# A change to a kernel

A Trainium2 kernel in Tile. Each change is traced through the code before it is run; then its result is given, and at the end why.

## The inputs

From the reference program:

~~~python
D_MODEL = 1024
BATCH = 1
SEQ = 512
DEPTH = 2
WINDOWS = (128, 512, 2048)
DILATIONS = (1, 4, 16)
N_GROUPS = 3
HEADS_PER_GROUP = 8
HEAD_DIM = 128
N_ATTN_HEADS = N_GROUPS * HEADS_PER_GROUP
ATTN_OUT_WIDTH = HEADS_PER_GROUP * HEAD_DIM
QKV_WIDTH = N_GROUPS * 3 * HEADS_PER_GROUP * HEAD_DIM
NUM_BUCKETS = 32
MAX_DISTANCE = 2048
LRU_WIDTH = D_MODEL
LRU_BLOCKS = 4
LRU_BLOCK_WIDTH = LRU_WIDTH // LRU_BLOCKS
LRU_CONV_WIDTH = 4
LRU_C = 8.0
D_FF = 3 * D_MODEL
FFN_CONV_WIDTH = 3
RMS_EPS = 1e-6
NEG_INF = -1e30
N_ATTN_LAYERS = (DEPTH + 1) // 2
N_LRU_LAYERS = DEPTH // 2
kernel_name = "hybrid_dilated_attn_rglru_convffn"
_drawn_inputs = setup_inputs
def setup_inputs(seed: int = 0) -> dict:
    key = jax.random.key(seed)
    ks = jax.random.split(key, 32)
    f32 = jnp.float32
    nrm = lambda k, shape, s: jax.random.normal(k, shape, f32) * s
    gain = lambda k: 1.0 + 0.05 * jax.random.normal(k, (DEPTH, D_MODEL), f32)
    a_target = jax.random.uniform(ks[20], (N_LRU_LAYERS, LRU_WIDTH), f32, 0.9, 0.999)
    p = a_target ** (1.0 / LRU_C)
    lam = jnp.log(p) - jnp.log1p(-p)
    return {
        "x": nrm(ks[0], (BATCH, SEQ, D_MODEL), 1.0),
        "norm_mix_pre": gain(ks[1]),
        "norm_mix_post": gain(ks[2]),
        "norm_ffn_pre": gain(ks[3]),
        "norm_ffn_post": gain(ks[4]),
        "rel_bias": nrm(ks[5], (NUM_BUCKETS, N_ATTN_HEADS), 0.5),
        "attn_w_qkv": nrm(ks[6], (N_ATTN_LAYERS, D_MODEL, QKV_WIDTH), D_MODEL ** -0.5),
        "attn_w_o": nrm(ks[7], (N_ATTN_LAYERS, ATTN_OUT_WIDTH, D_MODEL), ATTN_OUT_WIDTH ** -0.5),
        "lru_w_in": nrm(ks[8], (N_LRU_LAYERS, D_MODEL, 2 * LRU_WIDTH), D_MODEL ** -0.5),
        "lru_conv_w": nrm(ks[9], (N_LRU_LAYERS, LRU_CONV_WIDTH, LRU_WIDTH), LRU_CONV_WIDTH ** -0.5),
        "lru_conv_b": nrm(ks[10], (N_LRU_LAYERS, LRU_WIDTH), 0.02),
        "lru_ga_w": nrm(ks[11], (N_LRU_LAYERS, LRU_BLOCKS, LRU_BLOCK_WIDTH, LRU_BLOCK_WIDTH), LRU_BLOCK_WIDTH ** -0.5),
        "lru_ga_b": nrm(ks[12], (N_LRU_LAYERS, LRU_BLOCKS, LRU_BLOCK_WIDTH), 0.02),
        "lru_gx_w": nrm(ks[13], (N_LRU_LAYERS, LRU_BLOCKS, LRU_BLOCK_WIDTH, LRU_BLOCK_WIDTH), LRU_BLOCK_WIDTH ** -0.5),
        "lru_gx_b": nrm(ks[14], (N_LRU_LAYERS, LRU_BLOCKS, LRU_BLOCK_WIDTH), 0.02),
        "lru_lambda": lam,
        "lru_w_out": nrm(ks[15], (N_LRU_LAYERS, LRU_WIDTH, D_MODEL), LRU_WIDTH ** -0.5),
        "ffn_w_up": nrm(ks[16], (DEPTH, D_MODEL, 2 * D_FF), D_MODEL ** -0.5),
        "ffn_conv_w": nrm(ks[17], (DEPTH, FFN_CONV_WIDTH, 2 * D_FF), FFN_CONV_WIDTH ** -0.5),
        "ffn_conv_b": nrm(ks[18], (DEPTH, 2 * D_FF), 0.02),
        "ffn_w_down": nrm(ks[19], (DEPTH, D_FF, D_MODEL), D_FF ** -0.5),
    }
def setup_inputs(seed=0):
    import zlib
    import numpy as np
    out = dict(_drawn_inputs(seed))
    spreads = {}
    factors = {'lru_ga_b': 28.589, 'lru_gx_b': 8.0}
    for name, (base, spread) in spreads.items():
        noise = np.random.default_rng([zlib.crc32(name.encode()), seed]).standard_normal(out[name].shape)
        drawn = base * np.exp(spread * noise) if base else spread * noise
        out[name] = __import__('jax').numpy.asarray(drawn.astype(out[name].dtype))
    for name, factor in factors.items():
        out[name] = (out[name] * factor).astype(out[name].dtype)
    return out
~~~

## The kernel

This version passes the check below. Parts that the changes do not touch are left out, as marked.

~~~python
import math
from contextlib import ExitStack
import numpy as np
import concourse.bass as bass
import concourse.tile as tile
from concourse import mybir
from concourse.masks import make_identity
from concourse._compat import with_exitstack
F32 = mybir.dt.float32
F32R = mybir.dt.float32r
I32 = mybir.dt.int32
AF = mybir.ActivationFunctionType
ALU = mybir.AluOpType
AX = mybir.AxisListType
P = 128
S = 512
D = 1024
KD = D // P
HEADS = 8
HD = 128
D_FF = 3 * D
EPS = 1e-6
NEG = -1e30
BUCKETS = 32
MAX_DISTANCE = 2048
SCALE = HD**-0.5
TOE = 384
W_UNITS = 8
RAW_BUFS = 3
GEN_BUFS = 28
TOE_BUFS = 2
CP_PAD = 8
WARM = 14
SHORT_ORDER = [
    ([0, 1], [0, 1, 2]), ([0], [3]), ([2, 3], [0]), ([1], [3]), ([2, 3], [1]), ([2], [2, 3]), ([3], [2, 3]),
]
def _bucket(dist):
    max_exact = BUCKETS // 2
    d = np.maximum(dist, 1).astype(np.float64)
    large = max_exact + (
        np.log(d / max_exact) / np.log(MAX_DISTANCE / max_exact) * (BUCKETS - max_exact)
    ).astype(np.int32)
    large = np.minimum(large, BUCKETS - 1)
    return np.where(dist < max_exact, dist, large).astype(np.int32)
# ... lines 45 to 48 left out
    rows = [
        np.where((n0 >= 0) & (n0 <= 128), _bucket(np.clip(n0, 0, 128)), BUCKETS),
        np.where((n1 >= 0) & (n1 <= 127), _bucket(np.clip(n1, 0, 127) * 4), BUCKETS),
        np.where((n1 >= 0) & (n1 <= 127) & (n1 % 4 == 0), _bucket(np.clip(n1, 0, 127) // 4 * 16), BUCKETS),
    ]
# ... lines 54 to 60 left out
    block = (p[:, None] // 32 == np.arange(4)[None, :]).astype(np.float32)
# ... lines 62 to 93 left out
):
    nc = tc.nc
    ctx.enter_context(tc.manual_schedule())
    cp = ctx.enter_context(tc.tile_pool(name="cp", bufs=1))
    twice = cp.tile([P, CP_PAD], F32, tag="pad", name="pad")
    htp = ctx.enter_context(tc.tile_pool(name="htp", bufs=1))
    wp = ctx.enter_context(tc.tile_pool(name="wp", bufs=W_UNITS))
    gp = ctx.enter_context(tc.tile_pool(name="gp", bufs=GEN_BUFS))
    sp = ctx.enter_context(tc.tile_pool(name="sp", bufs=8))
    pp = ctx.enter_context(tc.tile_pool(name="pp", bufs=8, space=bass.MemoryType.PSUM))
    dp = ctx.enter_context(tc.tile_pool(name="dp", bufs=1, space=bass.MemoryType.DRAM))
    uid = [0]
    def nm(s):
        uid[0] += 1
        return f"{s}{uid[0]}"
    def gen(dt=F32, s="g"):
        return gp.tile([P, 512], dt, tag="g", name=nm(s))
    def psum(s="ps"):
        return pp.tile([P, 512], F32, tag="ps", name=nm(s))
    def small(cols, s="s"):
        return sp.tile([P, cols], F32, tag=f"s{cols}", name=nm(s))
    mm = nc.tensor.matmul
    ident = cp.tile([P, P], F32, tag="ident", name="ident")
    make_identity(nc, ident)
    x_sb = cp.tile([P, 4, D], F32, tag="x_sb", name="x_sb")
    def gain(src, layer, eng=nc.gpsimd):
        g = cp.tile([P, D], F32, tag="gain", name=nm("gain"), bufs=2)
        row = src[layer]
        eng.dma_start(g, bass.AP(tensor=row.tensor, offset=row.offset, ap=[[0, P], [1, D]]))
        return g
    def split(hi, lo, raw):
        nc.scalar.activation(hi, raw, AF.Copy)
        nc.vector.tensor_tensor(lo, raw, hi.bitcast(F32), op=ALU.subtract)
    plan = []
    state = {"dma": 0, "cv": 0, "live": 0, "next": 0, "hold": False}
    raws, units, pieces = {}, {}, []
    sides, first_tiles = [], []
    def parts_of(kind, raw):
        if kind == "feat":
            return [raw[:, :, m * P : (m + 1) * P] for m in range(2)]
        if kind == "value":
            return [raw[:, 2 * i : 2 * i + 2, :] for i in range(2)]
        if kind == "rows":
            return [raw[:, i : i + 1, :] for i in range(2)]
        return [raw]
    def pump(limit=2):
        for _ in range(limit):
            i = state["cv"]
            if not pieces and i < state["dma"]:
                pieces.extend((i, j, u) for j, u in enumerate(parts_of(plan[i][0], raws.pop(i))))
                state["cv"] += 1
            if pieces and state["live"] < W_UNITS:
                i, j, raw = pieces.pop(0)
                hi, lo = (
                    wp.tile([P] + list(raw.shape[1:]), F32R, tag=t, name=nm("w" + t)) for t in ("hi", "lo")
                )
                h = raw.shape[1] // 2
                cuts = [(slice(None), slice(0, h)), (slice(None), slice(h, 2 * h))]
                if raw.shape[1] == 1:
                    cuts = [(slice(None), slice(0, 1), slice(n, n + 512)) for n in (0, 512)]
                for c in cuts:
                    split(hi[c], lo[c], raw[c])
                units[i, j] = (hi, lo)
                state["live"] += 1
            while not pieces and state["dma"] < len(plan) and state["dma"] - state["cv"] < RAW_BUFS:
                load()
    def load():
        i = state["dma"]
        kind, kd, cols, srcs = plan[i]
        raw = wp.tile([P, kd, cols], F32, tag="raw", name=nm("raw"), bufs=RAW_BUFS)
        at = 0
        for src, n in srcs:
            if i < 2:
                for k in (0, 2):
                    nc.sync.dma_start(raw[:, k : k + 2, :], src[:, k : k + 2, :])
            else:
                nc.sync.dma_start(raw[:, :, at : at + n] if kind == "value" else raw[:, at : at + n, :], src)
            at += n
        raws[i] = raw
        state["dma"] += 1
    def chunk():
        i = state["next"]
        state["next"] += 1
        return i
    def take(i, j):
        while (i, j) not in units:
            before = state["live"]
            pump(1)
            assert before != state["live"]
        return units[i, j]
    def done(n=1):
        state["live"] -= n
    def side(steps, delay=1):
        sides.append([delay, steps])
    def tick():
        for s in list(sides):
            s[0] -= 1
            if s[0] <= 0:
                try:
                    s[0] = next(s[1])
                except StopIteration:
                    sides.remove(s)
        if not state["hold"]:
            pump(1 if state["live"] >= W_UNITS - 2 else 2)
    def drain():
        while sides:
            tick()
    def w_cols(w, c0):
        plan.append(("feat", KD, 256, [(w[:, c0 : c0 + 256].rearrange("(k p) c -> p k c", p=P), KD)]))
    def w_value(w, *cuts):
        for i in range(2):
            rows = w[i * 512 : (i + 1) * 512, :]
            plan.append(
                ("value", 4, 512, [(rows[:, c0 : c0 + n].rearrange("(k p) c -> p k c", p=P), n) for c0, n in cuts])
            )
    def w_rows(w, r0):
        plan.append(("rows", 2, D, [(w[r0 : r0 + 256, :].rearrange("(k p) c -> p k c", p=P), 2)]))
    PASSES = [(0, 0), (0, 1), (1, 0)]
    def mm3(dst, l, r, start, stop):
        for n, (a, b) in enumerate(PASSES):
            mm(dst, l[a], r[b], start=start and n == 0, stop=stop and n == 2)
    def rms(parts, before=None, after=None):
        ss, b, v, y, q = small(2), small(1), small(1), small(1), small(1)
        for i, h in enumerate(parts):
# ... lines 218 to 231 left out
    def root_table():
        one = small(1)
        nc.scalar.activation(one, ident[:, 0:1], AF.Sqrt)
    def halves(ap):
        return [ap[:, 0:512], ap[:, 512:1024]]
    def new_hT():
        return tuple(htp.tile([P, KD, S], F32R, tag=f"hT{i}", name=nm(f"hT{i}")) for i in range(2))
    def prenorm(t, hT, g, wait):
        xh, gh = halves(x_sb[:, t, :]), halves(g)
        xs = [gen(s="xs") for _ in range(2)]
        def gained(i):
            nc.vector.tensor_tensor(xs[i], xh[i], gh[i], op=ALU.mult)
        y, q = rms(xh, lambda: gained(0), lambda: gained(1))
        for i in range(2):
            nc.vector.tensor_scalar(xs[i], xs[i], y, q, op0=ALU.mult, op1=ALU.mult)
        yield wait
        transposed(t, xs, hT)
    def transposed(t, xs, hT, parts=(0, 1)):
        for i in parts:
            ps = psum("tr")
# ... lines 252 to 256 left out
            nc.scalar.activation(hi, ps3, AF.Copy)
            nc.vector.tensor_tensor(lo, ps3, hi.bitcast(F32), op=ALU.subtract)
    def first_norm(tiles, g):
        n = len(tiles)
        ss, b, v, y, q = (small(2)[:, :n] for _ in range(5))
        s1 = small(2)[:, :n]
        xs = {t: [gen(s="xs") for _ in range(2)] for t in tiles}
        for j, t in enumerate(tiles):
            for i, h in enumerate(halves(x_sb[:, t, :])):
                acc = (ss, s1)[i][:, j : j + 1]
                junk = gen(s="junk")
                if t == 0 and i:
                    nc.vector.tensor_tensor_reduce(
                        junk, h, h, scale=1.0, scalar=0.0, op0=ALU.mult, op1=ALU.add, accum_out=acc
                    )
                else:
                    nc.scalar.activation(junk, h, AF.Square, accum_out=acc)
        nc.vector.tensor_scalar(b, ss, -0.5 / D, -0.5 * EPS, op0=ALU.mult, op1=ALU.add)
        yield xs
        nc.vector.scalar_tensor_tensor(v, s1, -0.5 / D, b, op0=ALU.mult, op1=ALU.add)
        nc.scalar.activation(y, v, AF.Sqrt, scale=-2.0)
        nc.vector.reciprocal(y, y)
        if n == 1:
            nc.vector.scalar_tensor_tensor(q, y, v, y, op0=ALU.mult, op1=ALU.mult)
        else:
            nc.vector.tensor_tensor(q, y, v, op=ALU.mult)
            nc.vector.tensor_tensor(q, q, y, op=ALU.mult)
        nc.vector.scalar_tensor_tensor(y, q, 1.5, y, op0=ALU.add, op1=ALU.mult)
        for j, t in enumerate(tiles):
            for i, h in enumerate(halves(x_sb[:, t, :])):
                nc.vector.scalar_tensor_tensor(
                    xs[t][i], h, y[:, j : j + 1], halves(g)[i], op0=ALU.mult, op1=ALU.mult
                )
        yield xs
    def postnorm(t, banks, g, final):
        xh, gh = halves(x_sb[:, t, :]), halves(g)
        u = [gen(s="post") for _ in range(2)]
        def gained(i):
            nc.vector.tensor_tensor(u[i], banks[i], gh[i], op=ALU.mult)
        y, q = rms(banks, lambda: gained(0), lambda: gained(1))
        nc.vector.tensor_tensor(y, y, q, op=ALU.mult)
        for i in range(2):
            nc.vector.scalar_tensor_tensor(xh[i], u[i], y, xh[i], op0=ALU.mult, op1=ALU.add)
            if final:
                nc.sync.dma_start(out[0, t * P : (t + 1) * P, i * 512 : (i + 1) * 512], xh[i])
    def norms(t, banks, post_g, pre_g, hT):
        state["hold"] = t >= 2
        postnorm(t, banks, post_g, hT is None)
        if hT is not None:
            yield from prenorm(t, hT, pre_g, 3 if t == 3 else 4)
        if t == 3:
            state["hold"] = False
    def feat(W, hT, dst, n0, n1):
        for k in range(KD):
            mm3(
                dst[:, n0:n1],
                [w[:, k, :] for w in W],
                [h[:, k, n0:n1] for h in hT],
                k == 0,
                k == KD - 1,
            )
    def feat_tiles(n, hT, sink, halves=False):
        if halves:
            ids = [chunk() for _ in range(n)]
            W = {}
            banks = [psum() for _ in range(2 * n)]
            for hf in range(2):
                for j in range(2 * n):
                    if not hf:
                        W[j] = take(ids[j // 2], j % 2)
                    feat(W[j], hT, banks[j], hf * 256, hf * 256 + 256)
                    if hf:
                        done()
                        sink(j, banks[j])
                    tick()
            return
        for c in range(n):
            i = chunk()
            for m in range(2):
                ps = psum()
                feat(take(i, m), hT, ps, 0, S)
                done()
                sink(2 * c + m, ps)
                tick()
    def rows_proj(nchunks, act, order, post, pre):
        A = {}
        seq = []
        for _, cs in order:
            seq += [k for c in cs for k in (2 * c, 2 * c + 1) if k not in seq]
        def prep(n):
            for k in seq[:n]:
                if k not in A:
                    A[k] = act(k)
        def run():
            return rows_run(nchunks, A, prep, seq, order, post, pre)
        return prep, run
    def rows_run(nchunks, A, prep, seq, order, post, pre):
        post_g = gain(*post)
        pre_g, hT = (gain(*pre), new_hT()) if pre is not None else (None, None)
        W, banks = {}, {}
        left = {}
        uses = {k: 8 for k in range(2 * nchunks)}
        root_table()
        for tiles, chunks in order:
            for c in chunks:
                if c not in W:
                    i = chunk()
                    W[c] = (i, 0), (i, 1)
                last = len(tiles) == 1
                if last:
                    prep(seq.index(2 * c) + 4)
                    loop = [[(tiles[0], i, kk) for i in range(2) for kk in range(2)]]
                else:
                    loop = [[(t, i, kk) for t in tiles for i in range(2)] for kk in range(2)]
                for n, part in enumerate(loop):
                    prep(seq.index(2 * c + n) + 3)
                    for t, i, kk in part:
                        k = 2 * c + kk
                        if t not in banks:
                            banks[t] = [psum("acc"), psum("acc")]
                            left[t] = [2 * nchunks, 2 * nchunks]
                        mm3(
                            banks[t][i],
                            [a[:, t * P : (t + 1) * P] for a in A[k]],
                            [v[:, 0, i * 512 : (i + 1) * 512] for v in take(*W[c][kk])],
                            left[t][i] == 2 * nchunks,
                            left[t][i] == 1,
                        )
                        left[t][i] -= 1
                        uses[k] -= 1
                        if not uses[k]:
                            done()
                    for t in tiles:
                        if left[t] == [0, 0]:
                            side(norms(t, banks[t], post_g, pre_g, hT))
                    tick()
        return hT
    def act_split(srcs):
        def f(k):
            hi, lo = gen(F32R, "ahi"), gen(F32R, "alo")
            split(hi, lo, srcs[k])
            return hi, lo
        return f
    def columns(parts):
        n = sum(c for _, c in parts)
        st = gen(s="st")
        at = 0
        for src, c in parts:
            nc.gpsimd.dma_start(st[at : at + c, :P], src)
            at += c
        ps = psum("cols")
        nc.tensor.transpose(ps[:, :n], st[:n, :P], ident[:n, :n])
        res = cp.tile([P, n], F32, tag=f"cols{n}", name=nm("cols"), bufs=4 if n == 96 else 1)
        nc.vector.tensor_copy(res, ps[:, :n])
        return res
    ffn_cols, lru_cols = {}, []
    def feature_columns():
# ... lines 414 to 421 left out
        c8 = cp.tile([P, 8], F32, tag="c8", name="c8")
# ... lines 423 to 438 left out
        for layer in range(2):
# ... lines 440 to 443 left out
            yield 1
    def ffn(layer, hT, post, pre):
        ca, cc = ffn_cols[layer]
        def conv(ps, j):
# ... lines 448 to 456 left out
        gv = []
        def sink(b, ps, j):
            m = b % 2
            if b < 2:
                u = conv(ps, 2 * j + m)
                nc.scalar.activation(u, u, AF.Gelu_apprx_tanh)
                gv.append(u)
            else:
                u = conv(ps, 24 + 2 * j + m)
                nc.vector.tensor_tensor(gv[2 * j + m], gv[2 * j + m], u, op=ALU.mult)
        order = [([0, 1, 2, 3], range(9)), ([0], range(9, 12)), ([1], range(9, 12))]
        order += [([2, 3], [9]), ([2], [10, 11]), ([3], [10, 11])]
        prep, run = rows_proj(12, act_split(gv), order, post, pre)
# ... lines 470 to 474 left out
    def attention(hT, post, pre):
        e_sb = gen(s="e")
        back = cp.tile([P, P], F32, tag="back", name="back")
        res2 = cp.tile([P, 8], F32, tag="res", name="res")
        res, block = res2[:, 0:4], res2[:, 4:8]
        rowv = [dp.tile([8, TOE], F32, name=f"rowv{g}") for g in range(3)]
        skew = [dp.tile([8, P, TOE], F32, name=f"skew{g}") for g in range(3)]
        def biases():
            rb = cp.tile([BUCKETS + 1, 24], F32, tag="rb", name="rb")
            nc.gpsimd.memset(rb, NEG)
            nc.gpsimd.dma_start(rb[:BUCKETS, :], rel_bias)
            ohs = [gen(s="oh") for _ in range(3)]
            for g in range(3):
                nc.gpsimd.dma_start(ohs[g][: BUCKETS + 1, :TOE], c_onehot[:, g, :])
            yield 1
            for g in range(3):
                bv = gen(s="bv")
                ps = psum("bv")
                mm(ps[:8, :TOE], rb[:, g * 8 : (g + 1) * 8], ohs[g][: BUCKETS + 1, :TOE], start=True, stop=True)
                nc.vector.tensor_copy(bv[:8, :TOE], ps[:8, :TOE])
                nc.gpsimd.dma_start(rowv[g], bv[:8, :TOE])
                nc.gpsimd.dma_start(
                    skew[g],
                    bass.AP(tensor=rowv[g].tensor, offset=rowv[g].offset, ap=[[TOE, 8], [0, P], [1, TOE]]),
                )
                yield 3
            nc.gpsimd.dma_start(e_sb, c_e.rearrange("p a u -> p (a u)"))
            nc.gpsimd.dma_start(back, c_back)
            nc.gpsimd.dma_start(res2, c_res)
            yield 1
            yield from feature_columns()
        def toeplitz(dst, g, h, n):
            o = skew[g].offset + h * P * TOE + 127
            nc.gpsimd.dma_start(dst, bass.AP(tensor=skew[g].tensor, offset=o, ap=[[TOE - 1, P], [1, n]]))
        vrows = []
        st0 = cp.tile([P, 4, 2, 8], F32, tag="st0", name="st0")
        o0 = []
        def qk(ps, scale, permute):
            o = gen(s="qk")
            dst = o.rearrange("p (r u) -> p r u", r=4) if permute else o
            src = ps.rearrange("p (u r) -> p r u", r=4) if permute else ps
            if scale is not None:
                nc.scalar.activation(dst, src, AF.Copy, scale=scale)
            else:
                nc.vector.tensor_copy(dst, src)
            return o
        def values(vs, permute, midway=None):
            if permute:
                vd = dp.tile([S, 512], F32, name=f"vrows{len(vrows)}")
                vrows.append(vd)
            ids = [chunk(), chunk()]
            banks = {}
            begin = first_tiles[0] if first_tiles else None
            for t in range(4):
                if begin and t < 2:
                    begin(t)
                banks[t] = psum("v")
                for u in range(4):
                    W = take(ids[u // 2], u % 2)
                    steps = [(k, a, b) for k in (2 * u, 2 * u + 1) for a, b in PASSES]
                    if begin and t == 0:
                        steps.sort(key=lambda s: PASSES.index(s[1:]))
                    for k, a, b in steps:
                        mm(
                            banks[t],
                            hT[a][:, k, t * P : (t + 1) * P],
                            W[b][:, k % 2, :],
                            start=(k, a, b) == (0, 0, 0),
                            stop=(k, a, b) == (KD - 1, 1, 0),
                        )
                    if t == 3 and u % 2:
                        done(2)
                if begin and t == 0:
                    continue
                if begin and t == 1:
                    begin(2)
                for u in (0, 1) if begin and t == 1 else (t,):
                    o = gen(s="v")
                    nc.scalar.activation(o, banks[u], AF.Copy)
                    if permute:
                        nc.sync.dma_start(vd[u * P : (u + 1) * P, :], o)
                    else:
                        vs.append(o)
                if t == 3 and permute:
                    by_residue(vd, vs)
                if midway and t == 1:
                    midway()
                tick()
        def by_residue(vd, vs):
            for r in range(4):
                o = gen(s="vp")
                nc.sync.dma_start(o, vd.rearrange("(u r) c -> r u c", r=4)[r])
                vs.append(o)
        def qk_sink(q, k, permute):
            def f(b, ps):
                (q if b % 4 < 2 else k).append(qk(ps, SCALE if b % 4 < 2 else None, permute))
            return f
        def vtile(vs, t, part):
            return vs[t][:, part * P : (part + 1) * P]
        def scores(dst, ps, bias, mx):
            nc.vector.tensor_tensor_reduce(
                dst, ps, bias, scale=1.0, scalar=3 * NEG, op0=ALU.add, op1=ALU.max, accum_out=mx
            )
        def local(h, hh, q, k, v):
            T = gp.tile([P, 256], F32, tag="toe", name=nm("toe"), bufs=TOE_BUFS)
            toeplitz(T, 0, h, 256)
            L = [gen(s="L") for _ in range(2)]
# ... lines 582 to 618 left out
            for a in range(4):
                js = [1] if a == 0 else [0, 1]
                for j in js:
                    mm(po[:, a * P : (a + 1) * P], pts[a, j], vtile(v, a - 1 + j, h % 4), start=j == js[0], stop=j == 1)
            o = gen(s="o0")
            nc.scalar.activation(o, po, AF.Copy)
            o0.append(o)
        def strided(h, hh, qks, v):
            st1 = st1_box[0]
            mx = small(12)
            Ls = []
            for gi, (q, k) in enumerate(qks):
                T = gp.tile([P, 256], F32, tag="toe", name=nm("toe"), bufs=TOE_BUFS)
                toeplitz(T[:, :P], gi + 1, h, P)
                ps = psum("S")
                for r in range(4):
                    c = slice(r * P, (r + 1) * P)
                    mm(ps[:, c], q[hh][:, c], k[hh][:, c], start=True, stop=True)
                L = gen(s="L")
                for r in range(4):
                    c = slice(r * P, (r + 1) * P)
                    scores(L[:, c], ps[:, c], T[:, :P], mx[:, 4 * gi + r : 4 * gi + r + 1])
                Ls.append(L)
            M, nM, c0, den, s12 = small(4), small(4), small(4), small(4), small(8)
            nc.vector.tensor_tensor(M, mx[:, 0:4], mx[:, 4:8], op=ALU.max)
            nc.vector.tensor_tensor(M, M, st1[:, 0, h, :], op=ALU.max)
            nc.vector.tensor_scalar(nM, M, -1.0, None, op0=ALU.mult)
            nc.vector.tensor_tensor(c0, st1[:, 0, h, :], M, op=ALU.subtract)
            nc.scalar.activation(c0, c0, AF.Exp)
            for gi, L in enumerate(Ls):
                for r in range(4):
                    c = slice(r * P, (r + 1) * P)
# ... lines 651 to 683 left out
                res.unsqueeze(1).to_broadcast([P, 4, 4]), op=ALU.mult,
            )
            nc.vector.tensor_reduce(cn, cm.rearrange("p (a r) -> p a r", a=4), axis=AX.X, op=ALU.add)
            o3 = o0[h].rearrange("p (a c) -> p a c", a=4)
            nc.vector.tensor_tensor(o3, o3, cn.unsqueeze(2).to_broadcast([P, 4, P]), op=ALU.mult)
            yield 4
            po = psum("O")
            for r in range(4):
                c = slice(r * P, (r + 1) * P)
                for gi in range(2):
                    mm(po[:, c], vtile(v, r, 2 * gi + hh), pts[gi][:, c], start=gi == 0, stop=gi == 1)
            pt0 = psum("OT")
            for a in range(4):
                c = slice(a * P, (a + 1) * P)
                nc.tensor.transpose(pt0[:, c], o0[h][:, c], ident)
            o = gen(s="oT")
            nc.scalar.activation(o.rearrange("p (u r) -> p r u", r=4), po.rearrange("p (r u) -> p r u", r=4), AF.Copy)
            nc.vector.tensor_tensor(o, o, pt0, op=ALU.add)
            oT[h] = o
        st1_box, oT = [], {}
        def regroup():
            sel = gen(s="sel")
            nc.vector.tensor_tensor(
                sel[:, :256].rearrange("p (m r) -> p m r", r=4),
                st0.rearrange("p a s h -> p (a s h)").unsqueeze(2).to_broadcast([P, 64, 4]),
                res.unsqueeze(1).to_broadcast([P, 64, 4]),
                op=ALU.mult,
            )
            yield 1
            pst = psum("st")
            for a in range(4):
                mm(pst[:, :64], e_sb[:, a * P : (a + 1) * P], sel[:, a * 64 : (a + 1) * 64], start=a == 0, stop=a == 3)
            st1 = cp.tile([P, 2, 8, 4], F32, tag="st1", name="st1")
            nc.vector.tensor_copy(st1.rearrange("p s h r -> p (s h r)"), pst[:, :64])
            st1_box.append(st1)
        build = biases()
        next(build)
        for hp in range(4):
            q, k = [], []
            if hp % 2 == 0:
                v = []
                values(v, False)
            if hp == 0:
                first_tiles.clear()
                side(build)
            feat_tiles(2, hT, qk_sink(q, k, False))
            for hh in range(2):
                side(local(2 * hp + hh, hh, q, k, v), 1 + hh)
        side(regroup(), 4)
        prep, run = rows_proj(4, act_split(oT), SHORT_ORDER, post, pre)
        for hp in range(4):
            qs, ks, v = [], [], []
            feat_tiles(4, hT, qk_sink(qs, ks, True))
            both = [(qs[2 * g : 2 * g + 2], ks[2 * g : 2 * g + 2]) for g in range(2)]
            for hh in range(2):
                side(strided(2 * hp + hh, hh, both, v), 1 + hh)
            last = hp == 3
            values(v, True, (lambda: prep(2)) if last else None)
            if last:
                prep(4)
        return run()
    def lru(hT, post, pre):
        cl, c8 = lru_cols
        xb, xs = [], []
        def conv(ps, j):
            u = gen(s="xb")
            nc.scalar.activation(u, ps, AF.Identity, scale=cl[:, 24 + j : 25 + j], bias=cl[:, 32 + j : 33 + j])
            for d in (1, 2, 3):
# ... lines 752 to 760 left out
        def gates(n):
            W = take(chunk(), 0)
# ... lines 763 to 803 left out
        def gate(j):
            if j < len(hs) and j < len(gb):
                nc.vector.tensor_tensor(hs[j], hs[j], gb[j], op=ALU.mult)
        def gate_out(j2):
            def f(m, ps):
                u = gen(s="gb")
                nc.scalar.activation(u, ps, AF.Gelu_apprx_tanh)
                gb.append(u)
                gate(len(gb) - 1)
            feat_tiles(1, hT, f)
# ... lines 814 to 822 left out
        prep, run = rows_proj(4, act_split(hs), SHORT_ORDER, post, pre)
        prep(4)
        decay((2, 3))
        gate_out(2)
        gate_out(3)
        return run()
    qkv, w_in = attn_w_qkv[0], lru_w_in[0]
    for hp in range(4):
        if hp % 2 == 0:
            w_value(qkv, (2 * D + hp * 256, 512))
        for j in range(2):
            w_cols(qkv, j * D + hp * 256)
    for hp in range(4):
        for g, j in ((1, 0), (1, 1), (2, 0), (2, 1)):
            w_cols(qkv, g * 3 * D + j * D + hp * 256)
        w_value(qkv, *((g * 3 * D + 2 * D + hp * 256, 256) for g in (1, 2)))
    for c in range(4):
        w_rows(attn_w_o[0], c * 256)
    for layer in range(2):
        if layer:
            lru_parts = [("x", 0), ("x", 1), ("x", 2), ("g", 0), ("x", 3), ("g", 1), ("g", 2), ("g", 3)]
            for kind, n in lru_parts + [("b", n) for n in range(4)]:
                if kind == "g":
                    plan.append(("gate", 4, 256, [(w[0, n].rearrange("(k p) c -> p k c", p=P), 2) for w in (lru_ga_w, lru_gx_w)]))
# ... lines 847 to 855 left out
    def warm_up():
        one, ps = gen(F32R, "one"), psum("warm")
        nc.vector.memset(one.bitcast(F32), 1.0)
        for _ in range(WARM):
            mm(ps, one[:, :P], one, start=True, stop=True)
    hT = new_hT()
    warm_up()
    root_table()
    for i in range(2):
        c = slice(i * 512, (i + 1) * 512)
        nc.sync.dma_start(x_sb[:, 0, c], x[0, 0:P, c])
    g = gain(norm_mix_pre, 0, nc.sync)
    load()
    for t in range(1, 4):
        nc.sync.dma_start(x_sb[:, t, :], x[0, t * P : (t + 1) * P, :])
        if t == 1:
            load()
    norm_of = {t: first_norm(tiles, g) for t, tiles in ((0, [0]), (1, [1]), (2, [2, 3]))}
    def start(t):
        if t == 0:
            next(norm_of[0])
            xs = next(norm_of[0])
            pump(1)
# ... lines 879 to 892 left out
    hT = attention(hT, (norm_mix_post, 0), (norm_ffn_pre, 0))
    hT = ffn(0, hT, (norm_ffn_post, 0), (norm_mix_pre, 1))
    hT = lru(hT, (norm_mix_post, 1), (norm_ffn_pre, 1))
    ffn(1, hT, (norm_ffn_post, 1), None)
    drain()
_INS = [
# ... lines 899 to 902 left out
def kernel(**inputs):
# ... lines 904 to 911 left out
    for name, value in [(n, inputs[n]) for n in _INS] + list(consts.items()):
        a = _np.ascontiguousarray(value)
        arrays[f"in_{name}_dram"] = a
        args.append(nc.dram_tensor(f"in_{name}_dram", a.shape, _mybir.dt.from_np(a.dtype), kind="ExternalInput").ap())
    args.append(nc.dram_tensor("out_0_dram", (1, S, D), _mybir.dt.float32, kind="ExternalOutput").ap())
# ... lines 917 to 921 left out
~~~

## The check

Each version is built for the chip and then run in the instruction-level simulator with its race detector on. The run must end, and the outputs must be finite and agree with the reference within bounds. A version can fail by a data race, a semaphore race, a deadlock, NaN or inf, wrong values, a read of memory that it has not written, or a refusal by the build. The simulator fills memory that was never written with NaN and refuses most reads of bytes that still belong to an earlier tile. Tile gives a tile its slot at its first write; tiles of one tag take their slots in the order in which the code first writes them, while other ready work may be reordered; a deadlock over slots is found when the kernel is built.

## Change 1, to the kernel above

~~~diff
--- before.py
+++ after.py
@@ -34,6 +34,10 @@
 SHORT_ORDER = [
     ([0, 1], [0, 1, 2]), ([0], [3]), ([2, 3], [0]), ([1], [3]), ([2, 3], [1]), ([2], [2, 3]), ([3], [2, 3]),
 ]
+LAST_ORDER = [
+    ([0, 1], [0, 1, 2]), ([2], [0]), ([0], [3]), ([1], [3]), ([3], [0]), ([2, 3], [1]), ([2], [2, 3]), ([3], [2, 3]),
+]
+VALUE_STEPS = [(0, 1), (0, 2), (0, 3), (1, 0), (1, 1), (1, 2)]
 def _bucket(dist):
     max_exact = BUCKETS // 2
     d = np.maximum(dist, 1).astype(np.float64)
@@ -115,12 +119,20 @@
     mm = nc.tensor.matmul
     ident = cp.tile([P, P], F32, tag="ident", name="ident")
     make_identity(nc, ident)
-    x_sb = cp.tile([P, 4, D], F32, tag="x_sb", name="x_sb")
-    def gain(src, layer, eng=nc.gpsimd):
-        g = cp.tile([P, D], F32, tag="gain", name=nm("gain"), bufs=2)
-        row = src[layer]
-        eng.dma_start(g, bass.AP(tensor=row.tensor, offset=row.offset, ap=[[0, P], [1, D]]))
-        return g
+    xs_sb = []
+    def load_x(t, cuts=1):
+        xt = cp.tile([P, D], F32, tag="x", name=nm("x"), bufs=4)
+        n = D // cuts
+        for i in range(cuts):
+            c = slice(i * n, (i + 1) * n)
+            nc.sync.dma_start(xt[:, c], x[0, t * P : (t + 1) * P, c])
+        return xt
+    def gains(*srcs, eng=nc.gpsimd):
+        g = cp.tile([P, 2, D], F32, tag="gain", name=nm("gain"))
+        for i, (src, layer) in enumerate(srcs):
+            row = src[layer]
+            eng.dma_start(g[:, i, :], bass.AP(tensor=row.tensor, offset=row.offset, ap=[[0, P], [1, D]]))
+        return [g[:, i, :] for i in range(2)]
     def split(hi, lo, raw):
         nc.scalar.activation(hi, raw, AF.Copy)
         nc.vector.tensor_tensor(lo, raw, hi.bitcast(F32), op=ALU.subtract)
@@ -128,22 +140,28 @@
     state = {"dma": 0, "cv": 0, "live": 0, "next": 0, "hold": False}
     raws, units, pieces = {}, {}, []
     sides, first_tiles = [], []
+    total = {}
     def parts_of(kind, raw):
         if kind == "feat":
             return [raw[:, :, m * P : (m + 1) * P] for m in range(2)]
-        if kind == "value":
+        if kind == "held":
+            total["held"] = raw
+            return []
+        if kind in ("value", "sum0", "sum"):
             return [raw[:, 2 * i : 2 * i + 2, :] for i in range(2)]
         if kind == "rows":
             return [raw[:, i : i + 1, :] for i in range(2)]
         return [raw]
     def pump(limit=2):
         for _ in range(limit):
-            i = state["cv"]
-            if not pieces and i < state["dma"]:
+            while not pieces and state["cv"] < state["dma"]:
+                i = state["cv"]
                 pieces.extend((i, j, u) for j, u in enumerate(parts_of(plan[i][0], raws.pop(i))))
                 state["cv"] += 1
             if pieces and state["live"] < W_UNITS:
                 i, j, raw = pieces.pop(0)
+                if plan[i][0] in ("sum0", "sum"):
+                    raw = added(plan[i][0], j, raw)
                 hi, lo = (
                     wp.tile([P] + list(raw.shape[1:]), F32R, tag=t, name=nm("w" + t)) for t in ("hi", "lo")
                 )
@@ -157,6 +175,15 @@
                 state["live"] += 1
             while not pieces and state["dma"] < len(plan) and state["dma"] - state["cv"] < RAW_BUFS:
                 load()
+    def added(kind, j, raw):
+        if kind == "sum0" and j == 0:
+            total["sum"] = cp.tile([P, 4, 512], F32, tag="gain", name=nm("sum"))
+        h = slice(2 * j, 2 * j + 2)
+        part = total["sum"][:, h, :]
+        for n in range(2):
+            old = total["held"][:, h, :] if kind == "sum0" else part
+            nc.vector.tensor_tensor(part[:, n, :], old[:, n, :], raw[:, n, :], op=ALU.add)
+        return part
     def load():
         i = state["dma"]
         kind, kd, cols, srcs = plan[i]
@@ -167,7 +194,7 @@
                 for k in (0, 2):
                     nc.sync.dma_start(raw[:, k : k + 2, :], src[:, k : k + 2, :])
             else:
-                nc.sync.dma_start(raw[:, :, at : at + n] if kind == "value" else raw[:, at : at + n, :], src)
+                nc.sync.dma_start(raw[:, :, at : at + n] if kd == 4 and cols == 512 else raw[:, at : at + n, :], src)
             at += n
         raws[i] = raw
         state["dma"] += 1
@@ -206,6 +233,11 @@
             plan.append(
                 ("value", 4, 512, [(rows[:, c0 : c0 + n].rearrange("(k p) c -> p k c", p=P), n) for c0, n in cuts])
             )
+    def w_quarter(kind, w, i, cuts):
+        rows = w[i * 512 : (i + 1) * 512, :]
+        plan.append(
+            (kind, 4, 512, [(rows[:, c0 : c0 + n].rearrange("(k p) c -> p k c", p=P), n) for c0, n in cuts])
+        )
     def w_rows(w, r0):
         plan.append(("rows", 2, D, [(w[r0 : r0 + 256, :].rearrange("(k p) c -> p k c", p=P), 2)]))
     PASSES = [(0, 0), (0, 1), (1, 0)]
@@ -237,7 +269,7 @@
     def new_hT():
         return tuple(htp.tile([P, KD, S], F32R, tag=f"hT{i}", name=nm(f"hT{i}")) for i in range(2))
     def prenorm(t, hT, g, wait):
-        xh, gh = halves(x_sb[:, t, :]), halves(g)
+        xh, gh = halves(xs_sb[t]), halves(g)
         xs = [gen(s="xs") for _ in range(2)]
         def gained(i):
             nc.vector.tensor_tensor(xs[i], xh[i], gh[i], op=ALU.mult)
@@ -262,7 +294,7 @@
         s1 = small(2)[:, :n]
         xs = {t: [gen(s="xs") for _ in range(2)] for t in tiles}
         for j, t in enumerate(tiles):
-            for i, h in enumerate(halves(x_sb[:, t, :])):
+            for i, h in enumerate(halves(xs_sb[t])):
                 acc = (ss, s1)[i][:, j : j + 1]
                 junk = gen(s="junk")
                 if t == 0 and i:
@@ -283,13 +315,13 @@
             nc.vector.tensor_tensor(q, q, y, op=ALU.mult)
         nc.vector.scalar_tensor_tensor(y, q, 1.5, y, op0=ALU.add, op1=ALU.mult)
         for j, t in enumerate(tiles):
-            for i, h in enumerate(halves(x_sb[:, t, :])):
+            for i, h in enumerate(halves(xs_sb[t])):
                 nc.vector.scalar_tensor_tensor(
                     xs[t][i], h, y[:, j : j + 1], halves(g)[i], op0=ALU.mult, op1=ALU.mult
                 )
         yield xs
     def postnorm(t, banks, g, final):
-        xh, gh = halves(x_sb[:, t, :]), halves(g)
+        xh, gh = halves(xs_sb[t]), halves(g)
         u = [gen(s="post") for _ in range(2)]
         def gained(i):
             nc.vector.tensor_tensor(u[i], banks[i], gh[i], op=ALU.mult)
@@ -345,14 +377,15 @@
             seq += [k for c in cs for k in (2 * c, 2 * c + 1) if k not in seq]
         def prep(n):
             for k in seq[:n]:
-                if k not in A:
-                    A[k] = act(k)
+                a = None if k in A else act(k)
+                if a:
+                    A[k] = a
         def run():
             return rows_run(nchunks, A, prep, seq, order, post, pre)
         return prep, run
     def rows_run(nchunks, A, prep, seq, order, post, pre):
-        post_g = gain(*post)
-        pre_g, hT = (gain(*pre), new_hT()) if pre is not None else (None, None)
+        post_g, pre_g = gains(*[g for g in (post, pre) if g is not None])
+        hT = new_hT() if pre is not None else None
         W, banks = {}, {}
         left = {}
         uses = {k: 8 for k in range(2 * nchunks)}
@@ -393,6 +426,8 @@
         return hT
     def act_split(srcs):
         def f(k):
+            if isinstance(srcs, dict) and k not in srcs:
+                return None
             hi, lo = gen(F32R, "ahi"), gen(F32R, "alo")
             split(hi, lo, srcs[k])
             return hi, lo
@@ -518,10 +553,7 @@
             else:
                 nc.vector.tensor_copy(dst, src)
             return o
-        def values(vs, permute, midway=None):
-            if permute:
-                vd = dp.tile([S, 512], F32, name=f"vrows{len(vrows)}")
-                vrows.append(vd)
+        def values(vs):
             ids = [chunk(), chunk()]
             banks = {}
             begin = first_tiles[0] if first_tiles else None
@@ -551,15 +583,111 @@
                 for u in (0, 1) if begin and t == 1 else (t,):
                     o = gen(s="v")
                     nc.scalar.activation(o, banks[u], AF.Copy)
-                    if permute:
-                        nc.sync.dma_start(vd[u * P : (u + 1) * P, :], o)
-                    else:
-                        vs.append(o)
-                if t == 3 and permute:
-                    by_residue(vd, vs)
-                if midway and t == 1:
-                    midway()
+                    vs.append(o)
                 tick()
+        def sums(n):
+            def cut(i, j, h):
+                return hT[h][:, 4 * i : 4 * i + 4, j * 256 : (j + 1) * 256]
+            made = {}
+            run = [gen(s="run") for _ in range(2)]
+            steps = [
+                (3, [((1, 1), 1), ((0, 1), -1)]),
+                (2, [((0, 0), 1)]),
+                (4, [((1, 0), -1)]),
+                (1, [((0, 1), 1), ((0, 0), -1)]),
+            ]
+            def make():
+                for name, terms in steps:
+                    T = tuple(cp.tile([P, 4, 256], F32R, tag="x", name=nm("T"), bufs=4) for _ in range(2))
+                    made[name] = T
+                    for m in range(2):
+                        r = run[m].rearrange("p (k c) -> p k c", k=2)
+                        h = slice(2 * m, 2 * m + 2)
+                        parts = [(cut(*ij, x)[:, h, :].bitcast(F32), sg) for ij, sg in terms for x in range(2)]
+                        if name in (3, 1):
+                            (a, _), (b, _) = parts[:2]
+                            nc.vector.tensor_tensor(r, a, b, op=ALU.add)
+                            parts = parts[2:]
+                        for a, sg in parts:
+                            nc.vector.tensor_tensor(r, r, a, op=ALU.add if sg > 0 else ALU.subtract)
+                        split(T[0][:, h, :], T[1][:, h, :], r)
+                        yield 1
+            return made, make()
+        def product(banks, act, start, stop):
+            i = chunk()
+            for j in range(2):
+                W = take(i, j)
+                for u in range(2):
+                    for k in range(2):
+                        for n, (a, b) in enumerate(PASSES):
+                            mm(
+                                banks[u],
+                                act(a)[:, 2 * j + k, u * P : (u + 1) * P],
+                                W[b][:, k, :],
+                                start=start and (j, k, n) == (0, 0, 0),
+                                stop=stop and (j, k, n) == (1, 1, 2),
+                            )
+                done()
+        def value_steps(p0):
+            vds = [dp.tile([S, 512], F32, name=f"vrows{p0 + i}") for i in range(2)]
+            vrows.extend(vds)
+            T, make = sums(p0)
+            def block(i, j):
+                return lambda a: hT[a][:, 4 * i : 4 * i + 4, j * 256 : (j + 1) * 256]
+            def total_of(name):
+                return lambda a: T[name][a]
+            def two():
+                return [psum("vq") for _ in range(2)]
+            def out(p, s, tiles):
+                for u in range(2):
+                    t = 2 * s + u
+                    nc.sync.dma_start(vds[p][t * P : (t + 1) * P, :], tiles[u])
+            def each(dst, a, b, op):
+                for u in range(2):
+                    nc.vector.tensor_tensor(dst[u], a[u], b[u], op=op)
+            def steps():
+                q = two()
+                c = [gen(s="c") for _ in range(2)]
+                product(q, block(0, 0), True, True)
+                for u in range(2):
+                    nc.scalar.activation(c[u], q[u], AF.Copy)
+                product(q, block(1, 0), False, True)
+                o = [gen(s="v") for _ in range(2)]
+                for u in range(2):
+                    nc.scalar.activation(o[u], q[u], AF.Copy)
+                out(0, 0, o)
+                side(make)
+                yield
+                chunk()
+                q = two()
+                y = [gen(s="y") for _ in range(2)]
+                product(q, total_of(3), True, True)
+                each(y, c, q, ALU.add)
+                yield
+                q = two()
+                product(q, total_of(2), True, True)
+                each(y, q, y, ALU.subtract)
+                each(c, q, c, ALU.subtract)
+                yield
+                q = two()
+                product(q, block(1, 1), True, True)
+                each(c, q, c, ALU.subtract)
+                yield
+                q = two()
+                product(q, total_of(4), True, True)
+                o = [gen(s="v") for _ in range(2)]
+                each(o, y, q, ALU.subtract)
+                out(1, 0, o)
+                yield
+                chunk()
+                q = two()
+                product(q, total_of(1), True, True)
+                each(y, y, q, ALU.add)
+                each(c, c, q, ALU.subtract)
+                out(1, 1, y)
+                out(0, 1, c)
+                yield
+            return steps()
         def by_residue(vd, vs):
             for r in range(4):
                 o = gen(s="vp")
@@ -622,11 +750,15 @@
                     mm(po[:, a * P : (a + 1) * P], pts[a, j], vtile(v, a - 1 + j, h % 4), start=j == js[0], stop=j == 1)
             o = gen(s="o0")
             nc.scalar.activation(o, po, AF.Copy)
-            o0.append(o)
-        def strided(h, hh, qks, v):
+            od = dp.tile([P, 512], F32, name=f"o0d{h}")
+            nc.sync.dma_start(od, o)
+            o0.append(od)
+        def strided(h, hh, qks, v, ahead=None):
             st1 = st1_box[0]
             mx = small(12)
             Ls = []
+            ow = gen(s="ow")
+            nc.sync.dma_start(ow, o0[h])
             for gi, (q, k) in enumerate(qks):
                 T = gp.tile([P, 256], F32, tag="toe", name=nm("toe"), bufs=TOE_BUFS)
                 toeplitz(T[:, :P], gi + 1, h, P)
@@ -639,6 +771,8 @@
                     c = slice(r * P, (r + 1) * P)
                     scores(L[:, c], ps[:, c], T[:, :P], mx[:, 4 * gi + r : 4 * gi + r + 1])
                 Ls.append(L)
+                if ahead and not gi:
+                    yield 1
             M, nM, c0, den, s12 = small(4), small(4), small(4), small(4), small(8)
             nc.vector.tensor_tensor(M, mx[:, 0:4], mx[:, 4:8], op=ALU.max)
             nc.vector.tensor_tensor(M, M, st1[:, 0, h, :], op=ALU.max)
@@ -684,9 +818,9 @@
                 res.unsqueeze(1).to_broadcast([P, 4, 4]), op=ALU.mult,
             )
             nc.vector.tensor_reduce(cn, cm.rearrange("p (a r) -> p a r", a=4), axis=AX.X, op=ALU.add)
-            o3 = o0[h].rearrange("p (a c) -> p a c", a=4)
+            o3 = ow.rearrange("p (a c) -> p a c", a=4)
             nc.vector.tensor_tensor(o3, o3, cn.unsqueeze(2).to_broadcast([P, 4, P]), op=ALU.mult)
-            yield 4
+            yield 2 if ahead else 4
             po = psum("O")
             for r in range(4):
                 c = slice(r * P, (r + 1) * P)
@@ -695,7 +829,7 @@
             pt0 = psum("OT")
             for a in range(4):
                 c = slice(a * P, (a + 1) * P)
-                nc.tensor.transpose(pt0[:, c], o0[h][:, c], ident)
+                nc.tensor.transpose(pt0[:, c], ow[:, c], ident)
             o = gen(s="oT")
             nc.scalar.activation(o.rearrange("p (u r) -> p r u", r=4), po.rearrange("p (r u) -> p r u", r=4), AF.Copy)
             nc.vector.tensor_tensor(o, o, pt0, op=ALU.add)
@@ -718,29 +852,57 @@
             st1_box.append(st1)
         build = biases()
         next(build)
+        def step(n):
+            next(steps)
+            tick()
         for hp in range(4):
             q, k = [], []
             if hp % 2 == 0:
                 v = []
-                values(v, False)
+                values(v)
             if hp == 0:
                 first_tiles.clear()
                 side(build)
-            feat_tiles(2, hT, qk_sink(q, k, False))
+            if hp == 1:
+                steps = value_steps(0)
+            sink = qk_sink(q, k, False)
+            for j in range(2):
+                feat_tiles(1, hT, lambda m, ps: sink(2 * j + m, ps))
+                if hp:
+                    step(j)
             for hh in range(2):
                 side(local(2 * hp + hh, hh, q, k, v), 1 + hh)
         side(regroup(), 4)
-        prep, run = rows_proj(4, act_split(oT), SHORT_ORDER, post, pre)
+        prep, run = rows_proj(4, act_split(oT), LAST_ORDER, post, pre)
+        steps = value_steps(2)
         for hp in range(4):
             qs, ks, v = [], [], []
-            feat_tiles(4, hT, qk_sink(qs, ks, True))
-            both = [(qs[2 * g : 2 * g + 2], ks[2 * g : 2 * g + 2]) for g in range(2)]
-            for hh in range(2):
-                side(strided(2 * hp + hh, hh, both, v), 1 + hh)
             last = hp == 3
-            values(v, True, (lambda: prep(2)) if last else None)
+            sink = qk_sink(qs, ks, True)
+            heads = []
+            for j in range(4):
+                if j == 3:
+                    by_residue(vrows[hp], v)
+                if j == 2 and last:
+                    both = [(qs[:2], ks[:2])]
+                    heads = [strided(6 + hh, hh, both, v, True) for hh in range(2)]
+                    for g in heads:
+                        next(g)
+                feat_tiles(1, hT, lambda m, ps: sink(2 * j + m, ps))
+                if (hp, j) in VALUE_STEPS:
+                    step(j)
             if last:
+                both.append((qs[2:], ks[2:]))
                 prep(4)
+                for hh, g in enumerate(heads):
+                    next(g)
+                    side(g, 3 + hh)
+                for t in range(4):
+                    xs_sb[t] = load_x(t)
+            else:
+                both = [(qs[2 * g : 2 * g + 2], ks[2 * g : 2 * g + 2]) for g in range(2)]
+                for hh in range(2):
+                    side(strided(2 * hp + hh, hh, both, v), 1 + hh)
         return run()
     def lru(hT, post, pre):
         cl, c8 = lru_cols
@@ -827,15 +989,34 @@
         gate_out(3)
         return run()
     qkv, w_in = attn_w_qkv[0], lru_w_in[0]
+    def quarters(p0):
+        def q(kind, i, f):
+            return kind, qkv, i, [(g * 3 * D + 2 * D + (p0 + f) * 256, 256) for g in (1, 2)]
+        return [
+            [q("value", 0, 0), q("value", 1, 0)],
+            [q("held", 0, 0), q("sum0", 0, 1)],
+            [q("sum", 1, 1)],
+            [q("sum", 1, 0)],
+            [q("value", 1, 1)],
+            [q("held", 0, 1), q("sum0", 1, 1)],
+        ]
     for hp in range(4):
+        if hp == 1:
+            parts = iter(quarters(0))
         if hp % 2 == 0:
             w_value(qkv, (2 * D + hp * 256, 512))
         for j in range(2):
             w_cols(qkv, j * D + hp * 256)
+            if hp:
+                for q in next(parts):
+                    w_quarter(*q)
+    parts = iter(quarters(2))
     for hp in range(4):
-        for g, j in ((1, 0), (1, 1), (2, 0), (2, 1)):
+        for c, (g, j) in enumerate(((1, 0), (1, 1), (2, 0), (2, 1))):
             w_cols(qkv, g * 3 * D + j * D + hp * 256)
-        w_value(qkv, *((g * 3 * D + 2 * D + hp * 256, 256) for g in (1, 2)))
+            if (hp, c) in VALUE_STEPS:
+                for q in next(parts):
+                    w_quarter(*q)
     for c in range(4):
         w_rows(attn_w_o[0], c * 256)
     for layer in range(2):
@@ -861,13 +1042,11 @@
     hT = new_hT()
     warm_up()
     root_table()
-    for i in range(2):
-        c = slice(i * 512, (i + 1) * 512)
-        nc.sync.dma_start(x_sb[:, 0, c], x[0, 0:P, c])
-    g = gain(norm_mix_pre, 0, nc.sync)
+    xs_sb.append(load_x(0, 2))
+    g = gains((norm_mix_pre, 0), eng=nc.sync)[0]
     load()
     for t in range(1, 4):
-        nc.sync.dma_start(x_sb[:, t, :], x[0, t * P : (t + 1) * P, :])
+        xs_sb.append(load_x(t))
         if t == 1:
             load()
     norm_of = {t: first_norm(tiles, g) for t, tiles in ((0, [0]), (1, [1]), (2, [2, 3]))}
~~~

### Trace

1. Hunks in order.
- `LAST_ORDER`, `VALUE_STEPS`: new schedules.
- `x_sb` becomes four tiles of tag "x" (`bufs=4`, [P,1024] fp32). `gains` puts both gains in one [P,2,1024] tile of tag "gain", with the pool's `bufs=1`.
- `parts_of`/`pump`: kinds "held", "sum0", "sum"; `added` writes a [P,4,512] tile of tag "gain".
- `load`: the slice is chosen by `kd == 4 and cols == 512`.
- `w_quarter`; the norms read `xs_sb[t]`; `prep` and `act_split` skip missing keys.
- `values` loses its permuted path; `sums`, `product`, `value_steps` form the permuted values from block products; `T` tiles use tag "x".
- `o0` is staged in DRAM and reloaded as `ow`; `strided` gains `ahead`.
- The loops, the plan and the x loads are reordered; x is reloaded at the end of attention.

2. `load`. Value, held and sum entries are (4, 512) with cuts of 256 and take the column slice. "gate" is (4, 256) and keeps the row slice, as do "feat" and "rows". Plan entries 0 and 1 are still the two `w_value` entries that `i < 2` expects.

3. Plan against `chunk()`. For hp=1: feat; value, value (step 1, two `product` calls); feat; held, sum0 (step 2: bare `chunk()`, then `product`). For hp=2: two value entries, feat, sum, feat, sum. For hp=3: feat, value, feat, held, sum0. Six steps match six groups. The second loop places its six steps at `VALUE_STEPS` in both the plan and the code. `done()` runs once per unit, twice per `product`.

4. Algebra. With A = `block(i, j)` and B(i,f) the weight quarters, write a=A00, b=A10, c'=A01, d=A11 and e=B00, g=B10, f=B01, h=B11.
- The targets are (p0,s0)=ae+bg, (p1,s0)=af+bh, (p0,s1)=c'e+dg, (p1,s1)=c'f+dh.
- `sums`: T3=d−c', T2=T3+a (`run[m]` persists), T4=T2−b, T1=c'−a.
- Weight totals in plan order: e+f, e+f+h, e+f+h+g, then plain h, then f+h.
- Step 1: c=ae, o=ae+bg, the first target.
- Step 2: y=ae+(d−c')(e+f).
- Step 3: q=(d−c'+a)(e+f+h). Then y=q−y=af+(d−c'+a)h, and c=q−ae.
- Step 4: q=d(e+f+g+h), c=q−c = dg + c'(e+f+h) − af − ah.
- Step 5: o=y−(d−c'+a−b)h=af+bh, correct.
- Step 6: q=(c'−a)(f+h). y+q = c'f+dh, and c−q = dg+c'e. Both are correct, and `out(1, 1, y)`, `out(0, 1, c)` place them rightly.

5. The continued group in step 1. `product(q, block(1, 0), False, True)` accumulates after `stop` and after a ScalarE read. The Trainium skill, "PSUM — Partial Sum Buffer", states that `last_mm` leaves the written bits set and that a synchronised read inside a group is allowed. Each `q[u]` is its own bank and Tile orders read and write. In `each`, only one input is in PSUM, which is legal.

6. The held raw: is its slot overwritten before `added` reads it? In `pump`, held entry i advances `cv` with no pieces, and the `while` goes on to i+1 if it is loaded. With `cv`=i and `dma`=i+3 at refill, the loop takes i and i+1, `pieces` is non-empty, and no `load()` is traced until both sum0 pieces are popped. Load i+3 reuses held's raw slot only after both `added` calls. The refill `while not pieces` always restores three loads ahead, so i+1 is present.

7. Tag "gain", one slot. The first `g` is last read in `first_norm`, traced in `values` at hp=0 via `begin`. The first sum tile is written near hp=1, after that. Four sum tiles follow, each last read by `split` before the next sum0. The last sum0 is at (1,2) of the second loop, long before `rows_run` calls `gains`. Later `gains` calls wait on the previous norms. Are tile 3's norms traced by then? `norms` is a side whose `postnorm` and the gain reads of `prenorm` run before its first `yield`, on the tick after the last matmul. For the final layer, `pre_g` is unwritten and unread.

8. Tag "x", four slots. The initial x tiles end in `first_norm`. `make` starts on the tick after step 1 (delay 1) and makes one `m` per tick; each name takes two slots.
- Ticks at hp=1: A (after step 1) makes T3 m0; the two feat ticks make T3 m1 and T2 m0. Step 2 reads T3 complete. Tick D makes T2 m1. All four slots are held by T3 and T2.
- hp=2 opens with `values`, four ticks. Tick 1 writes T4 into the slots of T3, whose readers (step 2) are traced. Tick 2 finishes T4. Tick 3 starts name 1: `split(T[0][:, h, :], T[1][:, h, :], r)` needs two new "x" slots.
- Live then: T2 (read in step 3, after the first feat of hp=2, not yet traced) and T4 (read in step 5). No slot is free until step 3's matmuls finish.

9. Does that wait form a cycle? The T1 write is a ScalarE copy plus a VectorE subtract. The kernel enters `tc.manual_schedule()`; whether that pins traced order per engine, the Trainium skill does not say. If it does, ScalarE and VectorE block at T1. Step 3's matmuls need the sum-entry units. Plan positions: the values pair (4 units), feat (2), sum (2), which totals 8 = `W_UNITS`. After step 2's `done`, tick D pumps two; ticks 1 and 2 of `values` pump at most two each, after `take` has forced the four value units at t=0.
- At tick D feat and sum0 units are done; live is what was prefetched, plus up to 2. By t=0 live is at least 4. Tick 1 brings it to 6; tick 2 sees `live >= W_UNITS - 2` and pumps one, to 7. Earlier prefetch can only raise this to 8.
- Even with all eight units split early, the PE queue runs values t=3 and the feat matmuls before step 3, and these need PSUM slots. Eight banks rotate, and their evacuations on ScalarE are traced after T1. Between tick 3 and step 3 come bank t=3, two feat banks, `local` banks and two `vq` banks. `local` (left out) interleaves matmuls that depend on ScalarE and VectorE work: `pts` feed the printed `mm(po...)`. The `local` sides of hp=1 start at ticks 1 and 2, so their later stages lie between T1 and step 3 on PE. Those matmuls wait on engines that are stuck behind T1, which waits on step 3.

10. Second loop. Step 1 at (0,1): the tick makes T3 m0, and the feat ticks make T3 m1 and T2 m0. Step 2 follows, its tick makes T2 m1, and feat (0,3) makes T4 over T3. Step 3 precedes T1, so this round fits in four slots. `by_residue` reads `vrows[hp]` after the `out` calls, `vrows[2]` and `vrows[3]` by (1,2). The x reloads follow T1's last read. `ow` is loaded from a written DRAM tile. In `LAST_ORDER`, heads 6 and 7 resume at ticks 3 and 4 and finish at 5 and 6; `oT[6]` is needed at tick 9.

11. Weighing. The algebra, the plan, the held raw and the gain slot close. The fault left is T1 in the first round: six "x" tiles are needed against four slots, at a point where the freeing reader is traced later. If other ready work may be reordered past the blocked write, step 3 runs and frees the slots. Under traced order the cycle of step 9 holds, and the build finds it. A deadlock over the "x" slots is the forecast.

Verdict before the run: it deadlocks (chance of passing: 30 in 100).

### Result

The version deadlocked.

~~~text
DeadlockException: Deadlock detected!
Tile toe362_1925 (needed by I-1926, InstDMACopy from kernel.py::543) is waiting for a slot of tag 'toe' of pool 'gp' (bufs=2); all of that tag's slots are held by toe299_1590, toe312_1652.
Tile T241_1222 (needed by I-1227, InstActivation from kernel.py::137) is waiting for a slot of tag 'x' of pool 'cp' (bufs=4); all of that tag's slots are held by T180_937, T181_938, T206_1076, T207_1077.
If the tiles on a line above must be live at the same time, raise bufs= for their tag or give some of them another tag.
  line 1096, in kernel: with _tile.TileContext(nc) as tc:
~~~

## Trying a fix

Steps 8 and 9 found this fault. T241 is the first tile of name 1, with bufs=4 full; T180, T181, T206 and T207 are its predecessors T2 and T4. The wait of toe362 follows from it. Name 1 must be written after step 3's product.

~~~diff
--- before.py
+++ after.py
@@ -599,4 +599,8 @@
             def make():
                 for name, terms in steps:
+                    if name == 1:
+                        while "free" not in made:
+                            yield 1
+                        run[:] = [gen(s="run") for _ in range(2)]
                     T = tuple(cp.tile([P, 4, 256], F32R, tag="x", name=nm("T"), bufs=4) for _ in range(2))
                     made[name] = T
@@ -667,4 +671,5 @@
                 q = two()
                 product(q, total_of(2), True, True)
+                T["free"] = True
                 each(y, q, y, ALU.subtract)
                 each(c, q, c, ALU.subtract)
~~~

T1 is first written on the tick after step 3, so T2's readers stand ahead of it; the next feature tick completes it, well before step 6. The second round keeps its order. Fresh run tiles let the old pair go after T4, so the wait holds none of the 28 slots of tag g. The risk is a second deadlock hidden so far, over tag g or PSUM, in the partly left-out heads. Chance of passing: 66 in 100.

The patched version stopped with an error in the simulator.

~~~text
RuntimeError: I-752: start=False matmul into vq143_722 outside an open accumulation group in that PSUM bank (none started, already stopped, or the data belongs to another group): missing start=True?
~~~

### A second try, on top of the first

The run ends the first fault: the build no longer reports a deadlock, and a fault that it hid shows. `product(q, block(0, 0), True, True)` closes the group in each `vq` bank with its last matmul. After the ScalarE copy into `c`, `product(q, block(1, 0), False, True)` begins with start=False in the same two banks. I-752 into vq143_722 meets a group already stopped, which the simulator refuses; step 5 of the trace let it pass on the chip's rule for the written bits. The change brought in both calls. The second product needs a group of its own, with its sum added outside PSUM. Dropping the first stop would instead leave a group open across a read. Every other call of `product` passes True, True and needs no change.

~~~diff
--- before.py
+++ after.py
@@ -656,8 +656,7 @@
                 for u in range(2):
                     nc.scalar.activation(c[u], q[u], AF.Copy)
-                product(q, block(1, 0), False, True)
+                product(q, block(1, 0), True, True)
                 o = [gen(s="v") for _ in range(2)]
-                for u in range(2):
-                    nc.scalar.activation(o[u], q[u], AF.Copy)
+                each(o, c, q, ALU.add)
                 out(0, 0, o)
                 side(make)
~~~

The start=True matmul overwrites each bank after the copy has read it, and `each` gives o = ae + bg from one SBUF and one PSUM input. `c` still holds ae for the later steps, and no tile is added. Rounding moves by one fp32 add. What remains is a third fault further on, such as the cancellation in the block sums exceeding the bounds; the build has already passed every slot. Chance of passing: 82 in 100.

The patched version passed the check.

The last run confirms that both faults are gone; the first run already built without a deadlock. The patch cures them for the check; the patched version was not run on a chip. It gives up making T1 ahead of step 3 and accumulating `block(1, 0)` in PSUM, and two VectorE adds, one per bank, replace the two ScalarE copies into `o`. Rounding moves by more than the one fp32 add that the second try names, since the partial sums of bg no longer start from ae. The fresh `run` tiles were not tested alone. T4's write after step 2 still rests on the tick count, and could take the same guard.

## Why change 1 failed

A tile needs a free slot at its first write, by the check's text and the message; where the reader that frees the slot is traced after work behind that write, the wait can close on itself. Before the change `x_sb` was one tile of its own tag, and no other tile needed its slot.

The first run showed a second rule: the simulator refuses a start=False matmul, called with the arguments that `product` passes, in a bank whose group has been stopped. On the chip, by the Trainium skill, "PSUM — Partial Sum Buffer", the stop flag leaves the written bits set and a synchronised read inside a group is allowed. The continued product would then have added as step 5 says, so this second objection is the simulator's. Before the change each printed group ran from its start to its stop with no matmul continuing it afterwards.

On a chip. The build stops while the instructions are being ordered, so no program exists and nothing reaches a chip.

The trace in hindsight. Step 8 decided it: the tick count that puts T1's first write at tick 3 of `values`, with T2 and T4 holding the four slots, fits the message. Step 7's "Four sum tiles follow" holds only when counted from the first gain tile: `quarters` has two sum0 groups per call and is called twice, so there are four sum tiles in all, three after the first. Step 2 is false in giving every value entry cuts of 256: the `w_value` entries of the first loop have one cut of 512. Step 10 is false in "`oT[6]` is needed at tick 9": `([0, 1], [0, 1, 2])` takes six ticks and `([2], [0])` one, so `([0], [3])` needs heads 6 and 7 before the eighth tick; its finishing ticks 5 and 6 rest on left-out lines of `strided`. Neither step bears on the result. Step 9 rested on the left-out `local` and on an assumed meaning of `tc.manual_schedule()`. The result does not define `tc.manual_schedule()`; it shows that step 3 was not moved past the blocked write. Step 5 gave the chip's rule for the continued accumulation but not the simulator's, which refused it once the deadlock was gone; the patched version gives the second product its own group.

To carry over. When a tick-driven side generator allocates tiles of a shared tag, count live tiles tick by tick, including ticks from loops in between, and check that each first write is traced after the last reader of the slot it needs, or that this reader does not depend on work held behind the write. For the simulator, check also that no start=False matmul called with the arguments that `product` passes follows the stop of its group without a new start.
